# A change to a kernel

A Trainium2 kernel in raw Bass. Each change is traced through the code before it is run; then its result is given, and at the end why.

## The inputs

From the reference program:

~~~python
D_MODEL = 1024
BATCH = 1
SEQ = 256
DEPTH = 1
HEAD_DIM = 64
SB_HEADS = 8
SB_WIDTH = SB_HEADS * HEAD_DIM
RG_BLOCKS = 4
RG_BLOCK_DIM = 64
RG_WIDTH = RG_BLOCKS * RG_BLOCK_DIM
CA_HEADS = 4
CA_WIDTH = CA_HEADS * HEAD_DIM
D_MIX = SB_WIDTH + RG_WIDTH + CA_WIDTH
D_IN = 3 * SB_WIDTH + 2 * RG_WIDTH + CA_WIDTH
IN_SPLITS = (SB_WIDTH, 2 * SB_WIDTH, 3 * SB_WIDTH, 3 * SB_WIDTH + RG_WIDTH, 3 * SB_WIDTH + 2 * RG_WIDTH)
MEM_LEN = 256
CONV_WIDTH = 4
LRU_C = 8.0
SB_BLOCK = 128
N_EXPERTS = 64
TOP_K = 8
N_GROUPS = 8
TOPK_GROUPS = 4
D_EXPERT = 256
D_SHARED = 256
ROUTED_SCALE = 2.5
RMS_EPS = 1e-6
kernel_name = 'hybrid_stickbreak_rglru_memxattn_moe'
_drawn_inputs = setup_inputs
def setup_inputs(seed: int = 0) -> dict:
    key = jax.random.key(seed)
    ks = jax.random.split(key, 28)
    f = jnp.float32
    L = DEPTH
    def nrm(k, shape, fan_in):
        return jax.random.normal(k, shape, f) * fan_in ** -0.5
    def gain(k, shape):
        return 1.0 + 0.02 * jax.random.normal(k, shape, f)
    def small(k, shape):
        return 0.02 * jax.random.normal(k, shape, f)
    u = jax.random.uniform(ks[11], (L, RG_WIDTH), f, 0.9, 0.999)
    a0 = u ** (1.0 / LRU_C)
    lru_lambda = jnp.log(a0) - jnp.log1p(-a0)
    return {
        'x': jax.random.normal(ks[0], (BATCH, SEQ, D_MODEL), f),
        'mem': jax.random.normal(ks[1], (BATCH, MEM_LEN, D_MODEL), f),
        'norm_mix_g': gain(ks[2], (L, D_MODEL)),
        'norm_mem_g': gain(ks[3], (L, D_MODEL)),
        'w_in': nrm(ks[4], (L, D_MODEL, D_IN), D_MODEL),
        'conv_w': nrm(ks[5], (L, CONV_WIDTH, RG_WIDTH), CONV_WIDTH),
        'conv_b': small(ks[6], (L, RG_WIDTH)),
        'w_rgate': nrm(ks[7], (L, RG_BLOCKS, RG_BLOCK_DIM, RG_BLOCK_DIM), RG_BLOCK_DIM),
        'b_rgate': small(ks[8], (L, RG_WIDTH)),
        'w_igate': nrm(ks[9], (L, RG_BLOCKS, RG_BLOCK_DIM, RG_BLOCK_DIM), RG_BLOCK_DIM),
        'b_igate': small(ks[10], (L, RG_WIDTH)),
        'lru_lambda': lru_lambda,
        'w_mem_kv': nrm(ks[12], (L, D_MODEL, 2 * CA_WIDTH), D_MODEL),
        'q_norm_g': gain(ks[13], (L, HEAD_DIM)),
        'k_norm_g': gain(ks[14], (L, HEAD_DIM)),
        'g_out_sb': gain(ks[15], (L, SB_WIDTH)),
        'g_out_rg': gain(ks[16], (L, RG_WIDTH)),
        'g_out_ca': gain(ks[17], (L, CA_WIDTH)),
        'w_out': nrm(ks[18], (L, D_MIX, D_MODEL), D_MIX),
        'norm_ffn_g': gain(ks[19], (L, D_MODEL)),
        'w_router': nrm(ks[20], (L, D_MODEL, N_EXPERTS), D_MODEL),
        'router_bias': 0.01 * jax.random.normal(ks[21], (L, N_EXPERTS), f),
        'w_gate_e': nrm(ks[22], (L, N_EXPERTS, D_MODEL, D_EXPERT), D_MODEL),
        'w_up_e': nrm(ks[23], (L, N_EXPERTS, D_MODEL, D_EXPERT), D_MODEL),
        'w_down_e': nrm(ks[24], (L, N_EXPERTS, D_EXPERT, D_MODEL), D_EXPERT),
        'w_gate_sh': nrm(ks[25], (L, D_MODEL, D_SHARED), D_MODEL),
        'w_up_sh': nrm(ks[26], (L, D_MODEL, D_SHARED), D_MODEL),
        'w_down_sh': nrm(ks[27], (L, D_SHARED, D_MODEL), D_SHARED),
    }
def setup_inputs(seed=0):
    import zlib
    import numpy as np
    out = dict(_drawn_inputs(seed))
    spreads = {}
    factors = {'b_rgate': 3.591, 'b_igate': 2.779}
    for name, (base, spread) in spreads.items():
        noise = np.random.default_rng([zlib.crc32(name.encode()), seed]).standard_normal(out[name].shape)
        drawn = base * np.exp(spread * noise) if base else spread * noise
        out[name] = __import__('jax').numpy.asarray(drawn.astype(out[name].dtype))
    for name, factor in factors.items():
        out[name] = (out[name] * factor).astype(out[name].dtype)
    return out
~~~

## The kernel

This version passes the check below. Parts that the changes do not touch are left out, as marked.

~~~python
import concourse.bass as bass
from concourse import mybir
from contextlib import ExitStack
def hybrid_decoder_layer(
    nc: bass.Bass,
    x, x_t, mem, mem_t, vec_t, w_qk, w_v, w_rest, w_mem, wg_t, w_out, norm_ffn_g, w_router, router_bias,
    w_gate_e, w_up_e, w_down_e, w_gate_sh, w_up_sh, w_down_sh, out,
):
    F32, F32R, BF16, I32 = mybir.dt.float32, mybir.dt.float32r, mybir.dt.bfloat16, mybir.dt.int32
    ALU = mybir.AluOpType
    ACT = mybir.ActivationFunctionType
    AX = mybir.AxisListType
    P = 128
    _, SEQ, D = x.shape
    NT = SEQ // P
    KD = D // P
    HD = 64
    SB, RG, CA = 512, 256, 256
    SB_HEADS, CA_HEADS = SB // HD, CA // HD
    NE, GROUPS, DE = w_router.shape[2], 8, w_gate_e.shape[3]
# ... lines 21 to 23 left out
    FIXED, HALF, TABLE = 6, 30, 8
    STEPS, SHARED, RESIDUAL = KD // 2, 11, 14
    EPS = 1e-6
# ... lines 27 to 37 left out
    for i, kind in enumerate(kinds):
# ... lines 39 to 51 left out
    loads, freed_cells = [("gate", 0), ("up", 0)], []
    for g in groups:
        loads += [(part, e) for part in ("gate", "up", "down") for e in g.experts]
        freed_cells += [(part, e, g.index) for part in ("gate", "up") for e in g.experts]
        if g.index == 0:
            freed_cells += [("gate", 0, 0), ("up", 0, 0)]
        freed_cells += [("down", e, g.index) for e in g.experts]
# ... lines 59 to 65 stand in the diff
        cell_of[load] = cell_of[part, e]
        fill_of[load] = fill_of[part, e] + 1
        taken_from[load] = (part, e, at_group)
    fills_in_all = [max(fill_of[load] for load in loads if cell_of[load] == i) for i in range(CELLS)]
    KB = 1024
    base = (nc.sbuf_base + 31) // 32 * 32
    o_ring = base
    o_more = o_ring + 96 * KB
    o_A = o_more + 16 * KB
    o_R = o_A + 32 * KB
    o_V = o_R + 24 * KB
    o_O = o_V + 16 * KB
    def at(name, offset, shape, dt=F32):
        return nc.alloc_sbuf_tensor_at(name, shape, dt, offset=offset)
# ... lines 80 to 89 left out
    cell_at = [o_ring + 8 * KB * i for i in range(12)] + [o_A + 16 * KB, o_A + 24 * KB, o_R + 8 * KB, o_O + 8 * KB, o_more, o_more + 8 * KB]
    cell_gu = [at(f"cell_gu{i}", cell_at[i], [P, KD, DE]) for i in range(CELLS)]
    cell_d = [at(f"cell_d{i}", cell_at[i], [P, KH, D]) for i in range(CELLS)]
    s_gu = at("s_gu", cell_at[0], [P, 2, KD, DE])
    xT_in = at("xT_in", o_ring, [P, KD, SEQ])
# ... lines 95 to 102 stand in the diff
    memT_lo = at("memT_lo", o_A + 24 * KB, [P, KD, SEQ], F32R)
    w_kv_lo = at("w_kv_lo", o_ring + 72 * KB, [P, KD, 2 * CA], F32R)
    w_kv = at("w_kv", o_ring + 72 * KB, [P, KD, 2 * CA])
    ca_raw = at("ca_raw", o_ring + 64 * KB, [P, 2, NT, CA])
# ... lines 107 to 117 stand in the diff
    rg_a = r("rg_a", [P, 2, SEQ])
    rg_t = r("rg_t", [P, 2, SEQ])
    rg_u = r("rg_u", [P, 2, SEQ])
    y_sq = at("y_sq", o_R + 16 * KB, [P, KD, SEQ])
    x1_sq = at("x1_sq", o_R + 8 * KB, [P, D])
# ... lines 123 to 129 left out
    NZ = 3 * P
    beta = [r(f"beta{b}", [P, NZ]) for b in range(2)]
    keep = [r(f"keep{b}", [P, NZ]) for b in range(2)]
    rest = [r(f"rest{b}", [P, NZ + 2]) for b in range(2)]
# ... lines 134 to 145 left out
    gate = r("gate", [P, 2, SEQ])
    qkca = r("qkca", [P, 4, SEQ])
    v_ca = r("v_ca", [P, NT, CA])
    rstd_diag = at("rstd_diag", r.offset + 6 * KB, [P, NT, P])
    rstd_row = at("rstd_row", r.offset + 7 * KB, [P, SEQ])
    yT = r("yT", [P, KD, SEQ])
    x1 = at("x1", o_O, [P, NT, D])
    ov_xg = at("ov_xg", o_O + 8 * KB, [P, KD, P])
    g_ffn = at("g_ffn", o_O + 12 * KB + 2080 + 2 * KB, [P, D])
    rt = Space(o_O + 8 * KB)
# ... lines 156 to 193 left out
    caps = at("caps", r.offset + 4 * NE, [P, NE])
# ... lines 195 to 204 left out
    stat = r("stat", [P, 16])
# ... lines 206 to 209 left out
    ca_rs = r("ca_rs", [P, 2, NT, CA_HEADS])
    g_rs = r("g_rs", [P, 3, NT])
    grp = r("grp", [P, NT, 16])
    row = r("row", [P, 1])
# ... lines 214 to 216 left out
    before = r("before", [P, NE])
# ... lines 218 to 221 left out
    MIX, MEM, GOUT, CW, CB, BR, BI, LAM, QN, KN = 0, 8, 16, 24, 32, 34, 36, 38, 40, 41
    with ExitStack() as ctx:
        ps = ctx.enter_context(nc.psum_tensor("ps", [P, 8, 512], F32))
        U, T, Y, ACC = 0, 1, (2, 3), (4, 5, 6, 7)
        (
            xT_loaded, memT_loaded, x_loaded, mem_loaded, vec_loaded, wg_loaded, wV_loaded, kv_loaded, wo_loaded, x1_loaded,
            gffn_loaded, rt_loaded, rb_loaded, consts, zeroed, ssq_act, std_act, xn_dve, diag_dve, row_ps, row_act,
            xT_act, xT_dve, unit_ps, unit_act, unit_dve, conv_dve, z_ps,
            bc_act, mask_pool, w_dve, wT_ps, wT_act, o_ps, yT_dve, lam_act, lam_dve, gelu_dve, gelu_act,
            rg_act, camax_dve, cap_dve, oca_ps, oca_dve, yrg_dve, ysq_act, wo_ps, x1_dve, x2T_ps, x2T_act,
            x2T_dve, split_act, rt_ps, score_act, route_dve, count_ps, cnt_dve, s_gu_ps,
# ... lines 233 to 241 stand in the diff
            unit_ps unit_act unit_dve conv_dve z_ps bc_act mask_pool w_dve
            wT_ps wT_act o_ps yT_dve lam_act lam_dve gelu_dve gelu_act rg_act camax_dve cap_dve oca_ps
            oca_dve yrg_dve ysq_act wo_ps x1_dve x2T_ps x2T_act x2T_dve split_act rt_ps
            score_act route_dve count_ps cnt_dve s_gu_ps s_sg_act s_h_dve s_hT_ps s_hT_dve
# ... lines 246 to 262 stand in the diff
                walk.append(("z", i - 1))
            if 4 <= i <= 11:
# ... lines 265 to 272 stand in the diff
                       for g in gs for t in ts for half in range(2)]
        ACT_K, DVE_K = [0, 1, 4, 5], [2, 3, 6, 7]
        def freed(eng, n):
            count = owner[:n + 1].count(owner[n])
            eng.wait_ge(unit_act if owner[n] == "act" else unit_dve, count)
        def wait_loaded(eng, part, e):
            eng.wait_ge(cell_loaded[cell_of[part, e]], 16 * fill_of[part, e])
# ... lines 280 to 297 left out
        def load_cell(sp, part, e, src):
            i = cell_of[part, e]
            sp.dma_start((cell_d if part == "down" else cell_gu)[i][:], src).then_inc(cell_loaded[i], 16)
        def wait_cell(sp, part, e):
# ... lines 302 to 306 left out
            else:
                sp.wait_ge(y_ps if held == "down" else gu_ps, 2 * at_group + (1 if held == "gate" else 2))
        @block.sync
        def _(sp):
            sp.dma_start(xT_in[:], x_t).then_inc(xT_loaded, 16)
            for n in range(8):
                sp.dma_start(wA[n][:], w_qk[n]).then_inc(wA_loaded[n], 16)
# ... lines 314 to 318 left out
            for g in (2, 0, 1):
                if g == 0:
                    sp.dma_start(w_kv[:], w_mem).then_inc(kv_loaded, 16)
                sp.dma_start(wR[g][:], w_rest[g]).then_inc(wR_loaded[g], 16)
# ... lines 323 to 328 left out
            shared_of = {"gate": w_gate_sh, "up": w_up_sh, "down": w_down_sh}
            rows_of = {"gate": KD, "up": KD, "down": KH}
            def load_fixed(part, e):
                load_cell(sp, part, e, expert(experts_of[part], e - 1, rows_of[part]))
            def load_shared(part):
# ... lines 334 to 359 stand in the diff
            load_fixed("gate", 5)
            load_fixed("gate", 6)
            sp.wait_ge(ssq_act, 6)
            load_fixed("up", 5)
            sp.wait_ge(gates_dve, 1)
# ... lines 365 to 381 left out
            for e in groups[-1].experts:
                sp.dma_start(cell_d[cell_of["down", e]][:, :, 512:D], ranked(w_down_e, chosen[e - first], KH)[:, :, 512:D]).then_inc(tail_loaded, 16)
            def store(n):
                for half in range(2):
                    c = slice(half * 512, (half + 1) * 512)
                    for t, sem in ((0, out_act), (1, out_dve)):
                        sp.wait_ge(sem, 2 * n + half + 1)
                        sp.dma_start(out[0, t * P:(t + 1) * P, c], x1[:, t, c]).then_inc(stored, 16)
# ... lines 390 to 393 left out
            with nc.sync.If(n_more > 0):
                sp.wait_ge(y_ps, 2 * NG)
                with nc.sync.Fori(0, n_more) as i:
# ... lines 397 to 402 left out
                    sp.wait_ge(ov_y_ps, 2 * i + 1)
# ... lines 404 to 407 left out
        def _(pool):
            chain = [0]
            def link(ins):
                chain[0] += 1
                ins.then_inc(pool_chain, 1)
                pool.wait_ge(pool_chain, chain[0])
# ... lines 414 to 416 left out
            pool.memset(stat[:, 14:15], 0.0).then_inc(consts, 1)
# ... lines 418 to 424 left out
            link(pool.iota(row[:], pattern=[[0, 1]], base=0, channel_multiplier=1, allow_small_or_imprecise_dtypes=True))
            link(pool.memset(upper[:], 1.0))
            link(pool.affine_select(out=upper[:], in_=upper[:], compare_op=ALU.is_gt, fill=0.0, base=0,
                                    pattern=[[1, P]], channel_multiplier=-1))
# ... lines 429 to 445 stand in the diff
                        last = pool.affine_select(out=t[:, c * P:(c + 1) * P], in_=t[:, c * P:(c + 1) * P],
# ... lines 447 to 470 left out
            pool.tensor_tensor(y_sq[:, 0, :], y_sq[:, 0, :], y_sq[:, 1, :], ALU.add).then_inc(ysum_pool, 1)
            pool.wait_ge(unit_ps, 26)
            for k in (4, 6):
                pool.wait_ge(ysq_act, k + 2)
                pool.tensor_tensor(y_sq[:, k, :], y_sq[:, k, :], y_sq[:, k + 1, :], ALU.add).then_inc(ysum_pool, 1)
        @block.scalar
        def _(act):
            chain = [0]
            def link(ins):
                chain[0] += 1
                ins.then_inc(act_chain, 1)
                act.wait_ge(act_chain, chain[0])
            def squares(src, col, n0):
                for t in range(NT):
                    if n0 + t:
                        act.wait_ge(ssq_act, n0 + t)
                    nc.scalar.activation(ca_sq[:].rearrange("p a t c -> p (a t c)"), src[:, t, :], ACT.Square,
                                         accum_out=stat[:, col + t:col + t + 1]).then_inc(ssq_act, 1)
            def root(col, n):
                act.wait_ge(xn_dve, n)
                nc.scalar.activation(stat[:, col + 2:col + 4], stat[:, col + 2:col + 4], ACT.Sqrt).then_inc(std_act, 1)
            act.dma_start(vec[:], vec_t).then_inc(vec_loaded, 16)
            act.wait_ge(consts, 1)
            nc.scalar.activation(stat[:, 14:15], stat[:, 14:15], ACT.Sqrt).then_inc(act_chain, 1)
# ... lines 495 to 497 left out
            for k in ACT_K:
                nc.scalar.mul(hT[:, k, :], xT_in[:, k, :], vec[:, MIX + k:MIX + k + 1]).then_inc(xT_act, 1)
            def row():
                act.wait_ge(row_ps, 1)
                nc.scalar.copy(rstd_row[:], ps[:, 4, 0:SEQ]).then_inc(row_act, 1)
            def evac(n):
                act.wait_ge(unit_ps, n + 1)
# ... lines 505 to 512 stand in the diff
                    nc.scalar.mul(ca_raw[:, 1, n - 12, :], b[:, 0:CA], stat[:, n - 6:n - 5]).then_inc(unit_act, 1)
                else:
                    dst, bias = (rg_r, BR) if n == 20 else (rg_i, BI)
                    link(nc.scalar.activation(dst[:, 0, :], b[:, 0:SEQ], ACT.Sigmoid, bias=vec[:, bias:bias + 1]))
                    nc.scalar.activation(dst[:, 1, :], b[:, SEQ:2 * SEQ], ACT.Sigmoid,
                                         bias=vec[:, bias + 1:bias + 2]).then_inc(unit_act, 1)
# ... lines 519 to 523 left out
            def split_a(i):
                if i:
                    act.wait_ge(unit_ps, 8)
                    act.wait_ge(memT_loaded, 16)
                    for k in range(KD):
                        nc.scalar.mul(memT_hi[:, k, :], memT_in[:, k, :], vec[:, MEM + k:MEM + k + 1]).then_inc(ahi_act, 1)
# ... lines 530 to 540 stand in the diff
            root(0, 1)
            def square_and_gain(k):
                nc.scalar.activation(y_sq[:, k, :], yT[:, k, :], ACT.Square).then_inc(ysq_act, 1)
                nc.scalar.mul(yT[:, k, :], yT[:, k, :], vec[:, GOUT + k:GOUT + k + 1]).then_inc(yg_act, 1)
            for kind, n in walk:
                if kind == "unit" and owner[n] == "act":
                    evac(n)
                elif kind == "split_a":
# ... lines 549 to 554 stand in the diff
                    root(4, 3)
                    act.wait_ge(lam_dve, 1)
                    nc.scalar.activation(lam[:, 1, :], lam[:, 0, :], ACT.Exp).then_inc(lam_act, 1)
                elif kind == "row":
                    row()
                elif kind == "z":
# ... lines 561 to 563 left out
                    zb = ps[:, 4 + n % 2, 0:NZ]
                    nc.scalar.activation(beta[n % 2][:], zb, ACT.Sigmoid, scale=SCALE).then_inc(bc_act, 1)
                    nc.scalar.activation(keep[n % 2][:], zb, ACT.Sigmoid, scale=-SCALE).then_inc(bc_act, 1)
                elif kind == "t":
# ... lines 568 to 574 stand in the diff
                    for k in range(3):
                        act.wait_ge(yT_dve, k + 1)
# ... lines 577 to 582 left out
            act.wait_ge(unit_act, owner[:22].count("act"))
# ... lines 584 to 587 left out
            for h in range(CA_HEADS):
                act.wait_ge(camax_dve, h + 1)
                if h >= 2:
                    act.wait_ge(unit_ps, 27 + h - 2 + 1)
                for t in range(NT):
# ... lines 593 to 597 left out
                    else:
                        ins.then_inc(unit_act, 1)
            act.wait_ge(rg_dve, 1)
# ... lines 601 to 682 left out
        def _(dve):
            chain = [0]
            def link(ins):
                chain[0] += 1
                ins.then_inc(dve_chain, 1)
                dve.wait_ge(dve_chain, chain[0])
# ... lines 689 to 692 left out
            def inverse(col, n_std):
                dve.wait_ge(std_act, n_std)
                nc.vector.reciprocal(stat[:, col + 2:col + 4], stat[:, col + 2:col + 4]).then_inc(xn_dve, 1)
            dve.wait_ge(vec_loaded, 16)
            dve.wait_ge(xT_loaded, 16)
            for k in DVE_K:
                nc.vector.tensor_scalar(hT[:, k, :], xT_in[:, k, :], vec[:, MIX + k:MIX + k + 1], None,
                                        ALU.mult).then_inc(xT_dve, 1)
            link(nc.vector.tensor_scalar(lam[:, 2, :], vec[:, LAM:LAM + 2], -1.0, None, ALU.mult))
            nc.vector.tensor_tensor(lam[:, 0, :], vec[:, LAM:LAM + 2], lam[:, 2, :], ALU.min).then_inc(lam_dve, 1)
            def log1p():
# ... lines 704 to 719 left out
            def evac(n):
                dve.wait_ge(unit_ps, n + 1)
                b = ps[:, n % 4, :]
                if n < 8 or 14 <= n < 18:
# ... lines 724 to 735 stand in the diff
                    link(nc.vector.tensor_scalar(v_ca[:, n - 12, :], b[:, CA:2 * CA], rms, None, ALU.mult))
                    dst, src = ca_raw[:, 1, n - 12, :], b[:, 0:CA]
                else:
                    j = n - 18
                    nc.vector.tensor_scalar(qkca[:, 2 * j:2 * j + 2, :], b.rearrange("p (c q) -> p c q", c=2),
                                            vec[:, QN + j:QN + j + 1], None, ALU.mult).then_inc(unit_dve, 1)
                    return
                nc.vector.tensor_scalar(dst, src, rms, None, ALU.mult).then_inc(unit_dve, 1)
            def split_a(i):
                if i:
                    for k in range(KD):
                        dve.wait_ge(ahi_act, 2 + k)
                        nc.vector.scalar_tensor_tensor(memT_lo[:, k, :], memT_in[:, k, :], vec[:, MEM + k:MEM + k + 1],
# ... lines 749 to 755 stand in the diff
                nc.vector.tensor_tensor((wV_lo, w_kv_lo)[i // 2][:, c, :], (wV, w_kv)[i // 2][:, c, :],
                                        (wV_hi, w_kv_hi)[i // 2][:, c, :].bitcast(F32), ALU.subtract).then_inc(wlo_dve, 1)
            split_a(0)
# ... lines 759 to 762 left out
            for t in range(NT):
                nc.vector.tensor_scalar(rstd_diag[:, t, :], ident[:], stat[:, 2 + t:3 + t], None, ALU.mult).then_inc(diag_dve, 1)
            def conv():
# ... lines 766 to 778 left out
            def gelu_argument():
# ... lines 780 to 783 left out
                nc.vector.tensor_tensor(rg_g[:], rg_g[:], gate[:], ALU.mult).then_inc(gelu_dve, 1)
            for kind, n in walk:
# ... lines 786 to 794 left out
                elif kind == "z":
                    if n == 0:
                        dve.wait_ge(zeroed, 1)
# ... lines 798 to 800 left out
                    nc.vector.tensor_tensor_scan(rs[:, 0:P][:, ::-1], kp[:, 0:P][:, ::-1], zeros[:, 0:P], 1.0,
                                                 ALU.mult, ALU.add).then_inc(dve_chain, 1)
                    nc.vector.tensor_tensor_scan(rs[:, P + 1:NZ + 1][:, ::-1], kp[:, P:NZ][:, ::-1], zeros[:], 1.0,
                                                 ALU.mult, ALU.add).then_inc(dve_chain, 1)
                    chain[0] += 2
                    dve.wait_ge(dve_chain, chain[0])
# ... lines 807 to 818 left out
                elif kind == "log1p":
                    log1p()
                elif kind == "ca_square":
                    for u in range(10, 14):
                        freed(dve, u)
# ... lines 824 to 836 stand in the diff
                nc.vector.tensor_scalar(mx[:, :, h], mx[:, :, h], -SCALE, None, ALU.mult).then_inc(camax_dve, 1)
            def ca_norm(h):
                b = h % 2
                freed(dve, 22 + h)
                sums = stat[:, 8 + 2 * b:10 + 2 * b]
# ... lines 842 to 845 left out
            def ca_evac(h):
                dve.wait_ge(unit_ps, 28 + h)
                if h == 2:
                    dve.wait_ge(oca_ps, 1)
                if h == 3:
                    dve.wait_ge(unit_ps, 32)
                nc.vector.tensor_copy(ca_pT[h % 2][:], ps[:, (27 + h) % 4, :].rearrange("p (m q) -> p m q", m=2)).then_inc(unit_dve, 1)
            def ca_result(j):
                dve.wait_ge(unit_ps, 32 + j)
                nc.vector.tensor_copy(yT[:, 6 + j, :], ps[:, (31 + j) % 4, 0:SEQ]).then_inc(oca_dve, 1)
            def mean_square(g, width):
                dve.wait_ge(unit_ps, SUMS[g] + 1)
                nc.vector.tensor_scalar(g_rs[:, g, :], ps[:, SUMS[g] % 4, 0:NT], 1.0 / width, EPS, ALU.mult,
                                        ALU.add).then_inc(unit_dve, 1)
            def residual(u):
                g, t, half = projections[u]
                if t == 0 and half == 0:
                    dve.wait_ge(g_rt_act, g + 1)
# ... lines 864 to 904 left out
            def second_norm(t, meanwhile=()):
                dve.wait_ge(ssq_act, 5 + t)
                rms = stat[:, 2 + t:3 + t]
# ... lines 908 to 968 left out
            def build_pick(c):
                for column, v, width, n in pick_parts[c]:
                    for t in range(NT):
                        src = posm[:, t, v:v + n] if v < FIXED else posv[:, t, v - FIXED:v - FIXED + n]
# ... lines 973 to 1043 left out
            def extra_pair(i):
# ... lines 1045 to 1060 left out
                for half in range(2):
                    dve.wait_ge(ov_yhi_act, 2 * i + half + 1)
                    c = slice(half * 512, (half + 1) * 512)
                    nc.vector.scalar_tensor_tensor(ylo[:, c], ps[:, Y[half], :], ov_gslot[:], yhi[:, c].bitcast(F32),
                                                   ALU.mult, ALU.subtract).then_inc(ov_ylo_dve, 1)
            def group(g):
# ... lines 1067 to 1069 left out
                if g.index == TABLE:
                    dve.wait_ge(item_ps, 1)
                    nc.vector.tensor_copy(extra[:], ps[0:1, T, 0:2 * P]).then_inc(extra_dve, 1)
# ... lines 1073 to 1086 left out
                        shared_evac(t)
                    room_left()
# ... lines 1089 to 1095 stand in the diff
                    c = slice(half * 512, (half + 1) * 512)
# ... lines 1097 to 1103 stand in the diff
                c = slice(half * 512, (half + 1) * 512)
                nc.vector.tensor_copy(x1[:, 1, c], ps[:, ACC[2 + half], :]).then_inc(out_dve, 1)
            for g in groups:
                group(g)
            dve.wait_ge(residual_ps, 1)
            for half in range(2):
                result(half, 2 * half + 2)
            dve.wait_ge(extra_dve, 1)
            n_more = nc.vector.value_load(n_extra[0:1, 0:1], min_val=0, max_val=NE // 2)
            with nc.vector.If(n_more > 0):
                with nc.vector.Fori(0, n_more) as i:
                    extra_pair(i)
                dve.wait_ge(stored, 64)
# ... lines 1117 to 1119 left out
        def _(pe):
            mm = nc.tensor.matmul
            pe.wait_ge(consts, 2)
            for _ in range(WARM_UP):
                mm(ps[:, 0, 0:SEQ], ident[:], zeros[:], start=True, stop=True)
            def unit(n):
# ... lines 1126 to 1139 stand in the diff
                                pe.wait_ge(xT_act, ACT_K.index(k) + 1)
                            else:
                                pe.wait_ge(xT_dve, DVE_K.index(k) + 1)
# ... lines 1143 to 1152 stand in the diff
                        pe.wait_ge(alo_dve, 1 + KD * i)
                        for k in range(KD):
                            if k % 4 == 0:
                                pe.wait_ge(wlo_dve, 2 * i + k // 4 + 1)
                            for m, (a, w) in enumerate(((a_hi, w_hi), (a_lo, w_hi), (a_hi, w_lo))):
# ... lines 1158 to 1164 stand in the diff
                            last = nc.tensor.transpose(b[:, c:c + P], ca_raw[:, n - 18, t, m * P:(m + 1) * P], ident[:])
                elif n < 22:
# ... lines 1167 to 1180 left out
                elif n in SUMS:
                    g = SUMS.index(n)
                    pe.wait_ge(ysum_pool, g + 1)
# ... lines 1184 to 1192 left out
                last.then_inc(unit_ps, 1)
# ... lines 1194 to 1307 left out
            def shared_down(t, half):
                pe.wait_ge(s_hT_dve, t + 1)
                for kk in range(KH):
                    last = mm(ps[:, ACC[2 * t + half], :], s_hT[:, kk, t * P:(t + 1) * P],
                              cell_d[cell_of["down", 0]][:, kk, half * 512:(half + 1) * 512], start=False, stop=False,
                              skip_group_check=True)
# ... lines 1314 to 1381 left out
            def down(cells, sem, halves=range(2)):
# ... lines 1383 to 1404 left out
            def extra_pair(i):
# ... lines 1406 to 1426 left out
                pe.wait_ge(ov_h_dve, i + 1)
# ... lines 1428 to 1430 left out
                pe.wait_ge(ov_hTs_dve, i + 1)
                down((2, 5), ov_y_ps)
                pe.wait_ge(ov_yhi_act, 2 * i + 2)
                pe.wait_ge(ov_ylo_dve, 2 * i + 2)
                pe.wait_ge(ov_S_act, i + 1)
                scatter(S[0], last_ps)
            def group(g):
                buf, c0 = pick[g.chunk % 2], g.column
                source = xg[g.chunk % 2]
                if g.index == TABLE:
                    pe.wait_ge(item_dve, 1)
# ... lines 1442 to 1445 left out
                    last.then_inc(item_ps, 1)
# ... lines 1447 to 1450 left out
                if g.index == 1:
# ... lines 1452 to 1458 stand in the diff
                    slots_T(lambda t: buf[:, t, c0:c0 + P], lambda t: gate_of(t).rearrange("p n two -> p (n two)"), g.n, pt_ps)
                for part in ("gate", "up"):
                    for e in g.experts:
                        wait_loaded(pe, part, e)
                    gate_or_up(lambda k, c: source[:, k, c0 + c.start:c0 + c.stop], part, [cell_of[part, e] for e in g.experts],
# ... lines 1464 to 1485 left out
                if g.index == 0:
                    pe.wait_ge(gates_dve, 1)
# ... lines 1488 to 1578 left out
~~~

## The check

Each version is built for the chip and then run in the instruction-level simulator with its race detector on. The run must end, and the outputs must be finite and agree with the reference within bounds. A version can fail by a data race, a semaphore race, a deadlock, NaN or inf, wrong values, a read of memory that it has not written, or a refusal by the build. The simulator fills memory that was never written with NaN and refuses most reads of bytes that still belong to an earlier tile. The race detector takes semaphore waits and drains, with what follows from them, as order. Queue order serves between TensorE's matmuls and transposes, except in the row-tile case below; on another engine it does not order a compute instruction's write after an earlier compute instruction's read, whatever the distance. It also counts as data races, when nothing orders them, two engines on one PSUM bank and 32-partition quadrant, reads included; two matmuls from different row tiles of one tiling mode into one bank and quadrant; and two Pool instructions in which different Q7 cores both read or both write the same 16 partitions, the cores being counted from each operand's start partition. A wait on an engine's compute instruction covers its earlier compute instructions. Most reads of SBUF or PSUM bytes last written under another tensor's name are refused, padding included.

## Change 1, to the kernel above

~~~diff
--- before.py
+++ after.py
@@ -59,7 +59,7 @@
         if g.index == SHARED:
             loads.append(("down", 0))
             freed_cells.append(("down", 0, g.index))
-    cell_of = dict(zip(loads, [0, 1, 16, 4, 17, 5, 3, 2, 6, 9, 7, 10, 8, 11, 12, 13, 14, 15]))
+    cell_of = dict(zip(loads, [0, 1, 6, 4, 7, 5, 3, 2, 16, 9, 17, 10, 8, 11, 12, 13, 14, 15]))
     fill_of = {load: 1 for load in cell_of}
     taken_from = {}
     for load, (part, e, at_group) in zip(loads[CELLS:], freed_cells):
@@ -95,8 +95,8 @@
     memT_in = at("memT_in", o_ring + 8 * KB, [P, KD, SEQ])
     x_in = at("x_in", o_ring + 56 * KB, [P, NT, D])
     hT = at("hT", o_ring + 48 * KB, [P, KD, SEQ])
-    hT_hi = at("hT_hi", o_ring + 16 * KB, [P, KD, SEQ], F32R)
-    hT_lo = at("hT_lo", o_ring + 24 * KB, [P, KD, SEQ], F32R)
+    h_both = at("h_both", o_ring + 16 * KB, [P, 2, KD, SEQ], F32R)
+    hT_hi, hT_lo = h_both[:, 0], h_both[:, 1]
     wV_hi = at("wV_hi", o_ring + 32 * KB, [P, KD, 512], F32R)
     w_kv_hi = at("w_kv_hi", o_A, [P, KD, 512], F32R)
     memT_hi = at("memT_hi", o_A + 16 * KB, [P, KD, SEQ], F32R)
@@ -107,11 +107,16 @@
     ca_sq = at("ca_sq", o_ring + 68 * KB, [P, 2, NT, CA])
     mem_in = at("mem_in", o_ring + 88 * KB, [P, NT, D])
     wA = [at(f"wA{n}", o_A + 4 * KB * n, [P, KD, P]) for n in range(8)]
+    wA_lo = [at(f"wA_lo{n}", o_A + 4 * KB * n, [P, KD, P], F32R) for n in range(8)]
+    wA_hi = [at(f"wA_hi{b}", o_more + 4 * KB * b, [P, KD, P], F32R) for b in range(4)]
+    w2_both = at("w2_both", o_more, [P, 2, KD, CA], F32R)
     wo = at("wo", o_A, [P, KD, D])
     xg = [at(f"xg{b}", o_A + 8 * KB * b, [P, KD, 2 * P]) for b in range(2)]
     s_sg = at("s_sg", o_V + 4 * KB, [P, NT, DE])
     s_h = at("s_h", o_V + 6 * KB, [P, NT, KH, P])
     wR = [at(f"wR{g}", o_R + 8 * KB * g, [P, KD, 256]) for g in range(3)]
+    wR_lo = [at(f"wR_lo{g}", o_R + 8 * KB * g, [P, KD, 256], F32R) for g in range(2)]
+    wR_hi = [at(f"wR_hi{g}", o_more + 8 * KB * g, [P, KD, 256], F32R) for g in range(2)]
     r = Space(o_R)
     rg_r = r("rg_r", [P, 2, SEQ])
     rg_i = r("rg_i", [P, 2, SEQ])
@@ -233,9 +238,9 @@
             s_sg_act, s_h_dve, s_hT_ps, s_hT_dve, pick_dve, order_pool, perm_dve, perm_ps, ids_dve, gateT_ps, gateT_act, gatev_ps, split_dve, gather_ps, xg_act, xg_dve, gu_ps,
             sg_act, h_dve, hT_ps, hTs_dve, pt_ps, S_act, gslot_dve, y_ps, s_down_ps, yhi_act, ylo_dve,
             ov_pick_dve, ov_gather_ps, ov_xg_act, ov_xg_dve, ov_pt_ps, ov_S_act, ov_gslot_dve, ov_gu_ps,
-            ov_sg_act, ov_h_dve, ov_hT_ps, ov_hTs_dve, ov_y_ps, ov_yhi_act, ov_ylo_dve, item_dve, room_dve, caps_dve,
-            item_ps, extra_dve, last_ps, out_act, out_dve, stored, tail_loaded, residual_ps, act_chain, dve_chain, pool_chain, rg_dve, ca_ss_dve, ca_rt_act,
-            ca_rs_dve, gates_dve, ahi_act, alo_dve, whi_act, wlo_dve, yg_act, ysum_pool, g_rt_act,
+            ov_sg_act, ov_h_dve, ov_hT_ps, ov_hTs_dve, ov_y_ps, ov_yhi_act, ov_ylo_dve, item_dve, room_dve,
+            item_ps, extra_dve, last_ps, out_act, out_dve, stored, tail_loaded, residual_ps, act_chain, dve_chain, pool_chain, rg_dve, ca_dve, ca_rt_act,
+            gates_dve, win_hi_act, win_lo_pool, ahi_act, alo_dve, whi_act, wlo_dve, yg_act, ysum_pool, g_rt_act,
         ) = [ctx.enter_context(nc.semaphore(name)) for name in """
             xT_loaded memT_loaded x_loaded mem_loaded vec_loaded wg_loaded wV_loaded kv_loaded wo_loaded x1_loaded gffn_loaded
             rt_loaded rb_loaded consts zeroed ssq_act std_act xn_dve diag_dve row_ps row_act xT_act xT_dve
@@ -246,17 +251,18 @@
             pick_dve order_pool perm_dve perm_ps ids_dve gateT_ps gateT_act gatev_ps split_dve gather_ps xg_act xg_dve gu_ps sg_act h_dve hT_ps hTs_dve pt_ps S_act gslot_dve y_ps s_down_ps
             yhi_act ylo_dve ov_pick_dve ov_gather_ps ov_xg_act ov_xg_dve ov_pt_ps ov_S_act
             ov_gslot_dve ov_gu_ps ov_sg_act ov_h_dve ov_hT_ps ov_hTs_dve ov_y_ps ov_yhi_act ov_ylo_dve
-            item_dve room_dve caps_dve item_ps extra_dve last_ps out_act out_dve stored tail_loaded residual_ps act_chain dve_chain pool_chain rg_dve ca_ss_dve
-            ca_rt_act ca_rs_dve gates_dve ahi_act alo_dve whi_act wlo_dve yg_act ysum_pool g_rt_act
+            item_dve room_dve item_ps extra_dve last_ps out_act out_dve stored tail_loaded residual_ps act_chain dve_chain pool_chain rg_dve ca_dve
+            ca_rt_act gates_dve win_hi_act win_lo_pool ahi_act alo_dve whi_act wlo_dve yg_act ysum_pool g_rt_act
         """.split()]
         wA_loaded = [ctx.enter_context(nc.semaphore(f"wA_loaded{n}")) for n in range(8)]
         wR_loaded = [ctx.enter_context(nc.semaphore(f"wR_loaded{g}")) for g in range(3)]
         cell_loaded = [ctx.enter_context(nc.semaphore(f"cell_loaded{i}")) for i in range(CELLS)]
         block = ctx.enter_context(nc.Block())
-        owner = ["dve"] * 8 + ["act", "dve"] * 3 + ["dve"] * 4
+        owner = ["dve"] * 8 + ["act"] + ["dve"] * 3 + ["act"] + ["dve"] * 5
         owner += ["dve", "dve", "act", "act"] + ["act"] * 4 + ["dve"] * 5 + [None, None] + ["dve"] * 2
-        walk = [("unit", 0), ("unit", 1), ("row", 0), ("unit", 2), ("unit", 3), ("unit", 4), ("split_w", 0), ("unit", 5),
-                ("split_w", 1), ("unit", 6), ("mem_norm", 0), ("unit", 7), ("split_a", 1)]
+        walk = [("unit", 0), ("unit", 1), ("split_q", 2), ("row", 0), ("split_q", 3), ("unit", 2), ("split_q", 4), ("unit", 3),
+                ("split_q", 5), ("split_q", 6), ("unit", 4), ("split_w", 0), ("split_q", 7), ("unit", 5), ("split_w", 1), ("unit", 6),
+                ("mem_norm", 0), ("unit", 7), ("split_r", 2), ("split_a", 1)]
         for i in range(1, 15):
             walk.append(("unit", 7 + i))
             if i <= 8:
@@ -265,8 +271,9 @@
                 walk.append(("av", i - 4))
             if 3 <= i <= 10:
                 walk.append(("t", i - 3))
-            walk += {2: [("split_w", 2)], 3: [("split_w", 3)], 5: [("log1p", 0)], 7: [("ca_square", 0)], 8: [("ca_norm", 0)], 9: [("conv", 0)],
+            walk += {2: [("split_w", 2)], 3: [("split_w", 3)], 5: [("split_r", 0), ("log1p", 0)], 6: [("split_r", 1)], 7: [("ca_square", 0)], 8: [("ca_norm", 0)], 9: [("conv", 0)],
                      11: [("gelu", 0)]}.get(i, [])
+        IN_PARTS = list(range(2, 8)) + list(range(14, 18))
         rg_cols = {14: (0, 0), 15: (0, P), 16: (1, 0), 17: (1, P)}
         SUMS = (26, 33, 34)
         projections = [(g, t, half) for gs, ts in (((0,), (0, 1)), ((1, 2), (0,)), ((1, 2), (1,)))
@@ -334,26 +341,33 @@
                 i, src = cell_of[part, 0], shared_of[part][0].rearrange("(p k) n -> p k n", k=rows_of[part])
                 dst = cell_d[i][:] if part == "down" else s_gu[:, i]
                 sp.dma_start(dst, src).then_inc(cell_loaded[i], 16)
+            sp.wait_ge(unit_ps, 2)
+            sp.wait_ge(alo_dve, 1)
             load_fixed("gate", 1)
+            sp.wait_ge(ssq_act, 2)
             load_fixed("up", 1)
             sp.wait_ge(unit_ps, 10)
-            load_fixed("down", 1)
             load_fixed("gate", 2)
             load_fixed("up", 2)
             sp.wait_ge(unit_ps, 14)
             sp.dma_start(wo[:], w_out).then_inc(wo_loaded, 16)
+            load_fixed("gate", 4)
+            load_fixed("up", 4)
             sp.wait_ge(z_ps, SB_HEADS)
             sp.dma_start(x1[:], x[0].rearrange("(t p) d -> p t d", p=P)).then_inc(x1_loaded, 16)
+            sp.wait_ge(unit_ps, 18)
+            load_fixed("down", 1)
+            load_fixed("down", 2)
+            load_fixed("gate", 3)
+            load_fixed("up", 3)
             sp.wait_ge(o_ps, SB_HEADS)
             sp.dma_start(w_rt[:], w_router[0].rearrange("(p k) e -> p k e", k=KD)).then_inc(rt_loaded, 16)
             sp.dma_start(rbias[:], router_bias[0].partition_broadcast(P)).then_inc(rb_loaded, 16)
             load_shared("gate")
             load_shared("up")
-            load_fixed("down", 2)
             sp.wait_ge(unit_ps, 20)
-            for e in (3, 4):
-                for part in ("gate", "up", "down"):
-                    load_fixed(part, e)
+            load_fixed("down", 3)
+            load_fixed("down", 4)
             sp.wait_ge(unit_ps, 26)
             sp.dma_start(g_ffn[:], norm_ffn_g[0].partition_broadcast(P)).then_inc(gffn_loaded, 16)
             sp.wait_ge(wo_ps, len(projections))
@@ -429,17 +443,32 @@
             link(pool.iota(iota1[:], pattern=[[1, SEQ + SLOTS]], base=1, channel_multiplier=0,
                            allow_small_or_imprecise_dtypes=True))
             pool.memset(grp[:], HUGE).then_inc(consts, 1)
-            pool.wait_ge(xT_act, KD // 2)
-            pool.wait_ge(xT_dve, KD // 2)
-            pool.wait_ge(alo_dve, 1 + KD)
-            for b in range(2):
-                link(pool.memset(rest[b][:, P:P + 1], 1.0))
-                last = pool.memset(rest[b][:, NZ + 1:NZ + 2], 1.0)
-                link(last)
-            pool.memset(stat[:, 15:16], 0.0).then_inc(zeroed, 1)
+            def edges():
+                pool.wait_ge(xT_act, KD // 2)
+                pool.wait_ge(xT_dve, KD // 2)
+                pool.wait_ge(alo_dve, 1 + KD)
+                for b in range(2):
+                    link(pool.memset(rest[b][:, P:P + 1], 1.0))
+                    last = pool.memset(rest[b][:, NZ + 1:NZ + 2], 1.0)
+                    link(last)
+                pool.memset(stat[:, 15:16], 0.0).then_inc(zeroed, 1)
+            def split_q(n):
+                pool.wait_ge(win_hi_act, n - 1)
+                pool.tensor_tensor(wA_lo[n][:], wA[n][:], wA_hi[n % 4][:].bitcast(F32), ALU.subtract).then_inc(win_lo_pool, 1)
+            def split_r(g):
+                pool.wait_ge(win_hi_act, (8, 9, 7)[g])
+                for c in (slice(0, 4), slice(4, 8)):
+                    hi, lo = (w2_both[:, 0, c, :], w2_both[:, 1, c, :]) if g == 2 else (wR_hi[g][:, c, :], wR_lo[g][:, c, :])
+                    pool.tensor_tensor(lo, wR[g][:, c, :], hi.bitcast(F32), ALU.subtract).then_inc(win_lo_pool, 1)
             for kind, h in walk:
+                if kind == "split_q":
+                    split_q(h)
+                elif kind == "split_r":
+                    split_r(h)
                 if kind != "z":
                     continue
+                if h == 0:
+                    edges()
                 pool.wait_ge(bc_act, 2 * h + 2)
                 for t, off in ((keep[h % 2], 1.0), (beta[h % 2], 0.0)):
                     for c in (0, 2):
@@ -505,8 +534,6 @@
                 b = ps[:, n % 4, :]
                 if n < 10:
                     nc.scalar.mul(v_sb[:, n - 8, :], b, stat[:, n - 6:n - 5]).then_inc(unit_act, 1)
-                elif n < 12:
-                    nc.scalar.mul(ca_raw[:, 0, n - 10, :], b[:, 0:CA], stat[:, n - 8:n - 7]).then_inc(unit_act, 1)
                 elif n < 14:
                     act.wait_ge(xn_dve, 4)
                     link(nc.scalar.mul(v_ca[:, n - 12, :], b[:, CA:2 * CA], stat[:, n - 6:n - 5]))
@@ -530,11 +557,20 @@
                 else:
                     act.wait_ge(xT_act, KD // 2)
                     act.wait_ge(xT_dve, KD // 2)
-                    nc.scalar.copy(hT_hi[:], hT[:]).then_inc(ahi_act, 1)
+                    nc.scalar.copy(hT_hi, hT[:]).then_inc(ahi_act, 1)
             def split_w(i):
                 act.wait_ge((wV_loaded, kv_loaded)[i // 2], 16)
                 c = slice(i % 2 * 4, i % 2 * 4 + 4)
                 nc.scalar.copy((wV_hi, w_kv_hi)[i // 2][:, c, :], (wV, w_kv)[i // 2][:, c, :]).then_inc(whi_act, 1)
+            def split_q(n):
+                act.wait_ge(wA_loaded[n], 16)
+                if n >= 6:
+                    act.wait_ge(unit_ps, n - 3)
+                nc.scalar.copy(wA_hi[n % 4][:], wA[n][:]).then_inc(win_hi_act, 1)
+            def split_r(g):
+                act.wait_ge(wR_loaded[g], 16)
+                act.wait_ge(unit_ps, 8 if g == 2 else 12)
+                nc.scalar.copy(w2_both[:, 0] if g == 2 else wR_hi[g][:], wR[g][:]).then_inc(win_hi_act, 1)
             split_a(0)
             act.wait_ge(x_loaded, 16)
             squares(x_in, 0, 0)
@@ -549,6 +585,10 @@
                     split_a(n)
                 elif kind == "split_w":
                     split_w(n)
+                elif kind == "split_q":
+                    split_q(n)
+                elif kind == "split_r":
+                    split_r(n)
                 elif kind == "mem_norm":
                     act.wait_ge(mem_loaded, 16)
                     squares(mem_in, 4, 2)
@@ -568,7 +608,7 @@
                     act.wait_ge(wT_ps, n + 1)
                     nc.scalar.copy(wT[n % 2][:], ps[:, 6, 0:NZ]).then_inc(wT_act, 1)
                 elif kind == "ca_norm":
-                    act.wait_ge(ca_ss_dve, 1)
+                    act.wait_ge(ca_dve, 1)
                     nc.scalar.activation(ca_rs[:], ca_rs[:], ACT.Sqrt).then_inc(ca_rt_act, 1)
                 elif kind == "gelu":
                     act.wait_ge(unit_ps, 18)
@@ -724,12 +764,17 @@
                     if n == 0:
                         dve.wait_ge(row_act, 1)
                     dst = qk[:, n, :] if n < 8 else xpad[:, n - 14, 3:3 + SEQ] if n < 16 else gate[:, n - 16, :]
-                    nc.vector.tensor_tensor(dst, b[:, 0:SEQ], rstd_row[:], ALU.mult).then_inc(unit_dve, 1)
+                    src = b[:, 0:SEQ]
+                    if n in IN_PARTS:
+                        src = dst
+                        link(nc.vector.reduce_sum(src, b.rearrange("p (i s) -> p s i", i=2), AX.X))
+                    nc.vector.tensor_tensor(dst, src, rstd_row[:], ALU.mult).then_inc(unit_dve, 1)
                     return
                 if n < 10:
                     dst, src, rms = v_sb[:, n - 8, :], b, stat[:, n - 6:n - 5]
                 elif n < 12:
-                    dst, src, rms = ca_raw[:, 0, n - 10, :], b[:, 0:CA], stat[:, n - 8:n - 7]
+                    dst, src, rms = ca_raw[:, 0, n - 10, :], ca_raw[:, 0, n - 10, :], stat[:, n - 8:n - 7]
+                    link(nc.vector.reduce_sum(src, b.rearrange("p (i s) -> p s i", i=2), AX.X))
                 elif n < 14:
                     dve.wait_ge(xn_dve, 4)
                     rms = stat[:, n - 6:n - 5]
@@ -749,7 +794,7 @@
                                                        memT_hi[:, k, :].bitcast(F32), ALU.mult, ALU.subtract).then_inc(alo_dve, 1)
                 else:
                     dve.wait_ge(ahi_act, 1)
-                    nc.vector.tensor_tensor(hT_lo[:], hT[:], hT_hi[:].bitcast(F32), ALU.subtract).then_inc(alo_dve, 1)
+                    nc.vector.tensor_tensor(hT_lo, hT[:], hT_hi.bitcast(F32), ALU.subtract).then_inc(alo_dve, 1)
             def split_w(i):
                 dve.wait_ge(whi_act, i + 1)
                 c = slice(i % 2 * 4, i % 2 * 4 + 4)
@@ -824,13 +869,13 @@
                     link(nc.vector.tensor_tensor(ca_sq[:], ca_raw[:], ca_raw[:], ALU.mult))
                     link(nc.vector.reduce_sum(ca_rs[:].rearrange("p a t h -> p (a t h)"),
                                               ca_sq[:].rearrange("p a t (h d) -> p (a t h) d", d=HD), AX.X))
-                    nc.vector.tensor_scalar(ca_rs[:], ca_rs[:], 1.0 / HD, EPS, ALU.mult, ALU.add).then_inc(ca_ss_dve, 1)
+                    nc.vector.tensor_scalar(ca_rs[:], ca_rs[:], 1.0 / HD, EPS, ALU.mult, ALU.add).then_inc(ca_dve, 1)
                 elif kind == "ca_norm":
                     dve.wait_ge(ca_rt_act, 1)
                     link(nc.vector.reciprocal(ca_rs[:], ca_rs[:]))
                     heads = ca_raw[:].rearrange("p a t (h d) -> p (a t h) d", d=HD)
                     nc.vector.tensor_tensor(heads, heads, ca_rs[:].rearrange("p a t h -> p (a t h)").unsqueeze(2)
-                                            .to_broadcast([P, 2 * NT * CA_HEADS, HD]), ALU.mult).then_inc(ca_rs_dve, 1)
+                                            .to_broadcast([P, 2 * NT * CA_HEADS, HD]), ALU.mult).then_inc(ca_dve, 1)
             def ca_max(h):
                 dve.wait_ge(unit_ps, 23 + h)
                 link(nc.vector.reduce_max(mx[:, :, h], ps[:, (22 + h) % 4, :].rearrange("p (t m) -> p t m", t=NT), AX.X))
@@ -1089,7 +1134,7 @@
                 if g.index == 1:
                     dve.wait_ge(gatev_ps, 1)
                     split_gates(gatesv, ps[:, U, 0:NT * NV].rearrange("p (t v) -> p t v", t=NT).unsqueeze(3))
-                    nc.vector.tensor_copy(caps[:], ps[:, U, 2 * P:2 * P + NE]).then_inc(caps_dve, 1)
+                    nc.vector.tensor_copy(caps[:], ps[:, U, 2 * P:2 * P + NE]).then_inc(room_dve, 1)
                 dve.wait_ge(gslot_dve, gates_summed(g))
                 for half in range(2):
                     dve.wait_ge(yhi_act, 2 * g.index + half + 1)
@@ -1097,7 +1142,7 @@
                     nc.vector.scalar_tensor_tensor(ylo[:, c], ps[:, Y[half], :], gslot[:, g.index % 2:g.index % 2 + 1],
                                                    yhi[:, c].bitcast(F32), ALU.mult, ALU.subtract).then_inc(ylo_dve, 1)
                 if g.index == 1:
-                    dve.wait_ge(caps_dve, 1)
+                    dve.wait_ge(room_dve, 2)
                     list_extra()
             def result(half, n_last):
                 dve.wait_ge(last_ps, n_last)
@@ -1126,14 +1171,24 @@
                 if n >= 4:
                     freed(pe, n - 4)
                 b = ps[:, n % 4, :]
-                if n < 8 or 14 <= n < 18:
+                if n in IN_PARTS:
                     if n < 8:
-                        pe.wait_ge(wA_loaded[n], 16)
-                        w, c = wA[n], 0
+                        if n == 2:
+                            pe.wait_ge(alo_dve, 1)
+                        pe.wait_ge(win_hi_act, n - 1)
+                        pe.wait_ge(win_lo_pool, n - 1)
+                        hi, lo, c = wA_hi[n % 4], wA_lo[n], 0
                     else:
                         g, c = rg_cols[n]
-                        pe.wait_ge(wR_loaded[g], 16)
-                        w = wR[g]
+                        pe.wait_ge(win_lo_pool, 10 + 2 * g)
+                        hi, lo = wR_hi[g], wR_lo[g]
+                    for k in range(KD):
+                        mm(b, hi[:, k, c:c + P], h_both[:, :, k, :], start=k == 0, stop=k == KD - 1, skip_group_check=True)
+                        last = mm(b[:, 0:SEQ], lo[:, k, c:c + P], hT_hi[:, k, :], start=False, stop=k == KD - 1,
+                                  skip_group_check=True)
+                elif n < 2:
+                    pe.wait_ge(wA_loaded[n], 16)
+                    w, c = wA[n], 0
                     for k in range(KD):
                         if n == 0:
                             if k in ACT_K:
@@ -1143,10 +1198,12 @@
                         last = mm(b[:, 0:SEQ], w[:, k, c:c + P], hT[:, k, :], start=k == 0, stop=k == KD - 1)
                 elif n < 14:
                     if n in (10, 11):
-                        pe.wait_ge(wR_loaded[2], 16)
+                        pe.wait_ge(win_lo_pool, 8)
                         c = (n - 10) * P
                         for k in range(KD):
-                            last = mm(b[:, 0:CA], hT[:, k, c:c + P], wR[2][:, k, :], start=k == 0, stop=k == KD - 1)
+                            mm(b, hT_hi[:, k, c:c + P], w2_both[:, :, k, :], start=k == 0, stop=k == KD - 1, skip_group_check=True)
+                            last = mm(b[:, 0:CA], hT_lo[:, k, c:c + P], w2_both[:, 0, k, :], start=False, stop=k == KD - 1,
+                                      skip_group_check=True)
                     else:
                         i, c = (0, (n - 8) * P) if n < 10 else (1, (n - 12) * P)
                         a_hi, a_lo, w_hi, w_lo = ((hT_hi, hT_lo, wV_hi, wV_lo), (memT_hi, memT_lo, w_kv_hi, w_kv_lo))[i]
@@ -1158,7 +1215,7 @@
                                 last = mm(b, a[:, k, c:c + P], w[:, k, :], start=k == 0 and m == 0,
                                           stop=k == KD - 1 and m == 2)
                 elif n < 20:
-                    pe.wait_ge(ca_rs_dve, 1)
+                    pe.wait_ge(ca_dve, 2)
                     for m in range(2):
                         for t in range(NT):
                             c = m * SEQ + t * P
@@ -1452,7 +1509,7 @@
                     pe.wait_ge(gateT_act, 1)
                 if g.index == 2:
                     pe.wait_ge(gates_dve, 2)
-                    pe.wait_ge(caps_dve, 1)
+                    pe.wait_ge(room_dve, 2)
                 def picked_slots():
                     v = g.v
                     gate_of = (lambda t: gates2[:, t, v:v + g.n, :]) if v < FIXED else (lambda t: gatesv[:, t, v - FIXED:v - FIXED + g.n, :])
~~~

### Trace

1. The hunks, in order.
- `cell_of`: gate 1/up 1 go to cells 6/7 (ring+48, +56 KB); gate 3/up 3 go to cells 16/17 (o_more).
- `hT_hi`, `hT_lo` become views of `h_both`, same bytes (ring+16..32 KB).
- New: `wA_lo[n]` over `wA[n]`, `wA_hi[0..3]`, `w2_both`, `wR_hi[0..1]` in o_more, `wR_lo[g]` over `wR[g]`.
- Semaphores: `caps_dve` merges into `room_dve`; `ca_ss_dve`, `ca_rs_dve` merge into `ca_dve`; new `win_hi_act`, `win_lo_pool`.
- `owner`: unit 10 goes to dve. `walk` gains split_q 2..7, split_r 2, 0, 1.
- SP loads get new waits and order.
- Pool: `edges` moves to z 0; Pool computes lo parts.
- ACT: hi copies; evac of units 10/11 removed.
- DVE: `reduce_sum` over two bank halves.
- PE: three-term float32r matmuls for units 2-7, 10, 11, 14-17.

2. Cell map. Loads in order: gate0, up0, gate1, up1?, ... depends on `groups` (left out). Taking the SP order gate1, up1, down1, gate2 with single-expert groups would give gate1=6, up1=4; with groups of two experts, the list is gate1, gate2, up1, up2, down1, down2 = 6, 4, 7, 5, 3, 2; gate3, gate4, up3, up4, down3, down4 = 16, 9, 17, 10, 8, 11. The pair reading fits `down((2, 5), ...)` style pairs and the new waits, so it is used.

3. Gate 1 into cell 6 = ring+48 KB = `hT`. Readers of `hT`: PE units 0, 1 (`unit_ps` 2), ACT copy to `hT_hi`, DVE subtract (`alo_dve` 1, after `ahi_act` 1). Units 2-7, 10, 11, 14-17 now read `h_both`. Both waits stand before the load. Up 1 into cell 7 = `x_in`; ACT `squares(x_in, 0, 0)` ends at `ssq_act` 2, waited. Residual uses `x1`, reloaded. Closed on the printed readers.

4. Gate 2/up 2, cells 4/5 = ring+32..48 = `wV_hi`, read by units 8, 9: `unit_ps` 10. Gate 4/up 4, cells 9/10 = ring+72..88 = `w_kv`/`w_kv_lo`, read by units 12, 13: `unit_ps` 14; DVE's split precedes through `wlo_dve`. Down 1/2, cells 3/2 = `h_both`, last read by unit 17: `unit_ps` 18. Gate 3/up 3 in o_more: `wR_hi[0]` read by units 14, 15, `wR_hi[1]` by 16, 17, and by Pool, which unit 16 waits for (`win_lo_pool` 12). `unit_ps` 18 covers all. Down 3 (cell 8, `ca_raw`/`ca_sq`) and down 4 (`mem_in`) stay after `unit_ps` 20.

5. `wo` over o_A at `unit_ps` 14: `wA_lo` last read by unit 7; ordered.

6. split_q counts. `win_hi_act`: split_q n gives n-1 (1..6); split_r 2 gives 7, r0 8, r1 9, matching `(8, 9, 7)[g]`. `win_lo_pool`: 1..6, r2 gives 7, 8; r0 9, 10; r1 11, 12. PE waits 8 for units 10/11, 10+2g for 14-17. Consistent. Buffers: n=2,3,4,5 use `wA_hi` 2,3,0,1; n=6 reuses 2 after `unit_ps` 3 (unit 2 done, which waited on Pool's read at `win_lo_pool` 1); n=7 reuses 3 after `unit_ps` 4. Closed.

7. Aliases at o_A. `w_kv_hi` (o_A..+16 KB) and `memT_hi` (+16..24) are written by ACT after `unit_ps` 8 (split_a 1 waits; split_w 2 follows on the queue behind that wait). Units up to 7 waited for Pool's reads of `wA[n]`. `memT_lo` follows `ahi_act`. Ordered.

8. o_more. split_r 2 writes `w2_both[:,0]` (first 8 KB, over `wA_hi` 0, 1) after `unit_ps` 8; Pool writes `w2_both[:,1]` (over `wA_hi` 2, 3) after `win_hi_act` 7, which follows that wait. Pool's own earlier reads are covered through unit 7's wait on `win_lo_pool` 6. split_r 0/1 write after `unit_ps` 12, units 10, 11 done. Each new name is written before being read under that name. `wA_lo` in place over `wA`: ACT's read is done at `win_hi_act`; an elementwise in-place subtract across names already stands for `w_kv_lo` on DVE, and each element is read before its write. The two halves c touch disjoint bytes.

9. Pool-to-Pool rule: same-partition operands all start at partition 0, so each core keeps its own 16 partitions. No conflict. Pool touches only SBUF. Whether the build accepts a float32r output from Pool `tensor_tensor`, the Trainium skill does not say; this stays open.

10. o_R: `rg_r`, `rg_i` over `wR[0]`: ACT evac of units 20, 21 follows `unit_ps` 21, after units 14-17. `rg_a` and others: writers left out. In the base, `wR[2]` was last read by PE unit 11; now by ACT and Pool, which unit 10 waits for. Covered by any wait on unit 11.

11. Deadlock. ACT: row waits `row_ps`, after split_q 2 needing only a DMA. split_q 6 waits `unit_ps` 3; unit 2 needs split_q 2, Pool, `alo_dve` 1: available. split_q 7 needs unit 3. split_r 2 needs unit 7, which needs split_q 7 and `freed(3)` on DVE. Pool: split_r 2 before `edges` (`alo_dve` 9, from split_a 1, after split_r 2 on ACT). split_r 0 follows i=5 (unit 12, z 4) and waits `unit_ps` 12, already passed by evac 12. Unit 14 comes at i=7, after split_r 0 and z 4 on Pool; unit 16 (i=9) after split_r 1 (i=6). SP: the waits on `unit_ps` 2 come after `wR`, `w_kv` loads. `wo` and later waits rise monotonically; `z_ps` 8, `unit_ps` 18, `o_ps` 8 need no later load among the printed lines. No cycle found.

12. `owner`: 8+1+3+1+5 = 18, same length; acts at 8, 12. ACT `evac` handles both. DVE evac for 10 waits no `xn_dve`, but `stat[:, 2:4]` is DVE's own inverse, already used by unit 9 and `rstd_diag`. Counts derive from `owner`.

13. PSUM. First matmul: 512 columns, `start` at k=0, writes the whole bank and sets all bits; the rest accumulate. The Trainium skill, page "PSUM — Partial Sum Buffer", says a matmul without the first flag adds where the bit is set and `last_mm` changes nothing, so the double `stop` is harmless on a chip. Sums: hi·hi + lo·hi in columns 0-255, hi·lo in 256-511; `reduce_sum` over i adds them. Units 10/11 likewise with CA = 256. The moving operand `h_both[:, :, k, :]` is [128, 2, 256] against a flat [128, 512] output; counts agree. The reduce is linked before the in-place multiply, and `unit_dve` fires after both. `xpad[..., 3:3+SEQ]` as fp32 destination is element-aligned. Unit 2 reads `hT_hi` and `hT_lo` after `alo_dve` 1.

14. `ca_raw[:, 0]` is written by DVE at units 10/11, ring+64 KB; formerly ACT wrote unit 10's part. Unit 10's write follows `unit_ps` 11 either way.

15. Merged semaphores. `ca_dve`: both increments on DVE, the second behind `ca_rt_act` 1, which follows ACT's wait for 1. No ambiguity. `room_dve`: `room_left()` presumably gives the first increment, but its body, its group and its waiter are left out. If it increments once before group 1's `caps` copy, value 2 means caps; both come from one engine.

16. `edges` moved later: `rest` writes follow `alo_dve` 9, `zeroed` still gates DVE's z 0; ACT's `beta`/`keep` writes need unchanged orderings on ACT.

17. Weighing: no fault follows from the printed lines. Riskiest are the cell-6 load over `hT`, closed by `sp.wait_ge(unit_ps, 2)` and `alo_dve` 1, and the Pool float32r output and `room_dve` merge, undecided. Forecast: it passes.

Verdict before the run: it passes the check (chance of passing: 66 in 100).

### Result

The version passed the check. It also gave the right result on a Trainium2 chip.

## Why change 1 passed

A near version read memory that it had not written, or went out of bounds:

~~~text
RuntimeError: Attempt to read data for sbuf tensor h_both_92 (id: 49) accessed memory that's potentially conflicting with
  - hT_hi_90 (line 79, 
~~~

From that version to this one:

~~~diff
--- before.py
+++ after.py
@@ -96,7 +96,6 @@
     x_in = at("x_in", o_ring + 56 * KB, [P, NT, D])
     hT = at("hT", o_ring + 48 * KB, [P, KD, SEQ])
-    hT_hi = at("hT_hi", o_ring + 16 * KB, [P, KD, SEQ], F32R)
-    hT_lo = at("hT_lo", o_ring + 24 * KB, [P, KD, SEQ], F32R)
     h_both = at("h_both", o_ring + 16 * KB, [P, 2, KD, SEQ], F32R)
+    hT_hi, hT_lo = h_both[:, 0], h_both[:, 1]
     wV_hi = at("wV_hi", o_ring + 32 * KB, [P, KD, 512], F32R)
     w_kv_hi = at("w_kv_hi", o_A, [P, KD, 512], F32R)
@@ -155,5 +154,4 @@
     rstd_diag = at("rstd_diag", r.offset + 6 * KB, [P, NT, P])
     rstd_row = at("rstd_row", r.offset + 7 * KB, [P, SEQ])
-    both = at("both", r.offset + 5 * KB, [P, SEQ])
     yT = r("yT", [P, KD, SEQ])
     x1 = at("x1", o_O, [P, NT, D])
@@ -560,5 +558,5 @@
                     act.wait_ge(xT_act, KD // 2)
                     act.wait_ge(xT_dve, KD // 2)
-                    nc.scalar.copy(hT_hi[:], hT[:]).then_inc(ahi_act, 1)
+                    nc.scalar.copy(hT_hi, hT[:]).then_inc(ahi_act, 1)
             def split_w(i):
                 act.wait_ge((wV_loaded, kv_loaded)[i // 2], 16)
@@ -769,5 +767,5 @@
                     src = b[:, 0:SEQ]
                     if n in IN_PARTS:
-                        src = both[:]
+                        src = dst
                         link(nc.vector.reduce_sum(src, b.rearrange("p (i s) -> p s i", i=2), AX.X))
                     nc.vector.tensor_tensor(dst, src, rstd_row[:], ALU.mult).then_inc(unit_dve, 1)
@@ -776,5 +774,5 @@
                     dst, src, rms = v_sb[:, n - 8, :], b, stat[:, n - 6:n - 5]
                 elif n < 12:
-                    dst, src, rms = ca_raw[:, 0, n - 10, :], both[:], stat[:, n - 8:n - 7]
+                    dst, src, rms = ca_raw[:, 0, n - 10, :], ca_raw[:, 0, n - 10, :], stat[:, n - 8:n - 7]
                     link(nc.vector.reduce_sum(src, b.rearrange("p (i s) -> p s i", i=2), AX.X))
                 elif n < 14:
@@ -797,5 +795,5 @@
                 else:
                     dve.wait_ge(ahi_act, 1)
-                    nc.vector.tensor_tensor(hT_lo[:], hT[:], hT_hi[:].bitcast(F32), ALU.subtract).then_inc(alo_dve, 1)
+                    nc.vector.tensor_tensor(hT_lo, hT[:], hT_hi.bitcast(F32), ALU.subtract).then_inc(alo_dve, 1)
             def split_w(i):
                 dve.wait_ge(whi_act, i + 1)
~~~

The easiest place to break was the new read `h_both[:, :, k, :]`, the moving operand for units 2-7 and 14-17. The check refuses most reads of bytes last written under another tensor's name. The line that keeps it right is `hT_hi, hT_lo = h_both[:, 0], h_both[:, 1]`: ACT's `nc.scalar.copy(hT_hi, hT[:])` and DVE's `tensor_tensor(hT_lo, ...)` then write all 16 KB from `o_ring + 16 * KB` under the name `h_both`. Unit 2 reads them after `pe.wait_ge(alo_dve, 1)`, which follows `ahi_act` 1.

In the near version `hT_hi` and `hT_lo` were separate `at(...)` tensors on the same bytes. The writes landed under those names, and nothing wrote as `h_both`. The message names this pair: a read of `h_both_92` conflicting with `hT_hi_90`. It names no instruction; likely the first `mm` of unit 2. The rule comes from the message and the check's terms, not from a skill page. The base kernel also had separate tensors, but read them only under their own names.

The addresses of `h_both`, `hT_hi` and `hT_lo` and the waits were the same, so that refusal likely marks no harm on a chip (not run). The diff also drops the scratch tensor `both`, so that `reduce_sum` writes into its destination; the message as printed does not name `both`.

The trace in hindsight. Step 1 recorded the views and step 13 closed the order with `alo_dve` 1, but no step applied the name rule to `h_both`; step 8 applied it only to the o_more names and `wA_lo`. That was the risk the near version exposed. Step 2 guessed the pair layout of `groups`, and steps 3 and 4 rest on it. Steps 10 and 15 rested on left-out lines; step 15 guessed `room_left()`. The pass, in the check and on the chip, settles step 9 (float32r output from Pool `tensor_tensor` builds and runs) and the `room_dve` merge of step 15.

To carry over. When a change adds a combined tensor over bytes that other `at(...)` tensors already name, check that the producers write through views of that tensor before its first read; equal addresses and correct waits do not satisfy the check's name rule.
